# Four feed-forward layers with sparse and stick-breaking attention over 512 tokens

A Trainium2 kernel in raw Bass, and a series of changes to it. Each change is traced through the code, then its result is given.

The weights are streamed as 359 units through four slots: the sync engine loads unit u into `raw[u % NSLOT]`, ScalarE rounds it into `w_hi`, a subtraction forms the remainder `w_lo`, and the tensor engine adds three matmuls per tile (hi·hi, hi·lo, lo·hi) into PSUM. The counts `raw_landed`, `hi_done`, `lo_done` and `unit_done` order these steps, and ScalarE rounds `AHEAD` = 2 units in front of the tensor engine. VectorE forms `w_lo` for units 0 to 3 in `first_rest`, and gpsimd forms the rest in `rest`. VectorE also keeps the running sum of squares, evacuates PSUM and updates the residual `X`, while ScalarE evaluates the activations. All cross-engine order comes from explicit semaphores.

## The inputs

The reference program's inputs, by name, type and shape:

~~~text
x: float32 [1, 512, 1024]
n1_g: float32 [1, 1024]
ffn1_w_in: float32 [1, 1024, 5632]
ffn1_w_out: float32 [1, 2816, 1024]
n2_g: float32 [1, 1024]
w_in: float32 [1, 1024, 4936]
rel_bias: float32 [1, 8, 257]
w_branch_a: float32 [1, 512, 1024]
w_branch_b: float32 [1, 512, 1024]
w_out: float32 [1, 1024, 1024]
n3_g: float32 [1, 1024]
ffn2_w_in: float32 [1, 1024, 5632]
ffn2_w_out: float32 [1, 2816, 1024]
nf_g: float32 [1024]
l0_ff1_norm_2: float32 [1024]
l0_ff1_w_in_2: float32 [1024, 5632]
l0_ff1_w_out_2: float32 [2816, 1024]
l0_mix_norm_2: float32 [1024]
l0_sb_w_qkv_2: float32 [1024, 3072]
l0_sb_q_norm_2: float32 [64]
l0_sb_k_norm_2: float32 [64]
l0_sb_w_o_2: float32 [1024, 1024]
l0_ff2_norm_2: float32 [1024]
l0_ff2_w_in_2: float32 [1024, 5632]
l0_ff2_w_out_2: float32 [2816, 1024]
l1_ff1_norm_2: float32 [1024]
l1_ff1_w_in_2: float32 [1024, 5632]
l1_ff1_w_out_2: float32 [2816, 1024]
l1_mix_norm_2: float32 [1024]
l1_lru_w_in_2: float32 [1024, 2048]
l1_lru_conv_w_2: float32 [4, 1024]
l1_lru_conv_b_2: float32 [1024]
l1_lru_w_r_2: float32 [16, 64, 64]
l1_lru_b_r_2: float32 [1024]
l1_lru_w_i_2: float32 [16, 64, 64]
l1_lru_b_i_2: float32 [1024]
l1_lru_lambda_2: float32 [1024]
l1_lru_w_o_2: float32 [1024, 1024]
l1_ff2_norm_2: float32 [1024]
l1_ff2_w_in_2: float32 [1024, 5632]
l1_ff2_w_out_2: float32 [2816, 1024]
~~~

## The kernel

This version passes the check below. Parts that the changes do not touch are left out, as marked.

~~~python
from contextlib import ExitStack
import numpy as np
import concourse.bass as bass
from concourse import mybir
F32, F32R, BF16 = mybir.dt.float32, mybir.dt.float32r, mybir.dt.bfloat16
ACT, ALU = mybir.ActivationFunctionType, mybir.AluOpType
P = 128
TOK = 512
D = 1024
DT = D // P
FT = 2816 // P
QT = TOK // P
HD = 64
HEADS = 8
SB_HEADS = 16
CHUNK = 64
TOPK = min(256, TOK // 4)
EPS = 1e-6
NSLOT = 4
WARM = 16
AHEAD = 2
UK = 8
DOWN = [(0, 8), (8, 16), (16, FT)]
UP_UNITS, DOWN_UNITS = 2 * FT, len(DOWN) * DT
PROJ_UNITS, GATE_UNITS, QKV_UNITS, OUT_UNITS = 23, 3 * DT, 3 * DT, DT
FFN_UNITS = UP_UNITS + DOWN_UNITS
U_FFN1 = 0
U_PROJ = U_FFN1 + FFN_UNITS
U_GATE = U_PROJ + PROJ_UNITS
U_OUT = U_GATE + GATE_UNITS
U_FFN2 = U_OUT + OUT_UNITS
U_FFN3 = U_FFN2 + FFN_UNITS
U_QKV = U_FFN3 + FFN_UNITS
U_SBO = U_QKV + QKV_UNITS
U_FFN4 = U_SBO + OUT_UNITS
UNITS = U_FFN4 + FFN_UNITS
FFN_BASE = [U_FFN1, U_FFN2, U_FFN3, U_FFN4]
FFN_RES, MIX_RES = [0, 2, 3, 5], [1, 4]
S_START, S_FFN1, S_MIX1, S_FINAL, S_FFN3, S_MIX2 = range(6)
T_START, T_FFN1, T_MIX1, T_FINAL, T_FFN3, T_MIX2 = range(6)
G_FINAL = 6
FFN_STAT = [S_START, S_MIX1, S_FINAL, S_MIX2]
FFN_INPUT = [T_START, T_MIX1, T_FINAL, T_MIX2]
KI, QI, KB, VB, QB, QA, KA, VA = range(8)
PROJ = [(KI, 0)] + [(QI, t) for t in range(4)] + [(what, t) for t in range(4) for what in (QA, KA, VA)] + [
    (KB, 0), (VB, 0), (QB, 0), (QB, 1), (QB, 2), (QB, 3)]
PROJ_ALONE = 8
ROPE = [n for n, (what, _) in enumerate(PROJ) if what in (KI, QI, KB, QB)]
VALUES = [n for n, (what, _) in enumerate(PROJ) if what in (VA, VB)]
QUERY = (QI, QB, QA)
STORED = {KI: 0, QI: 1, QA: 5, KA: 9, VA: 13, KB: 17, VB: 18, QB: 19}
AGAIN = (U_GATE + NSLOT - 1) // NSLOT * NSLOT
QUARTER = HD // 8
PARTNER = [*range(QUARTER, 2 * QUARTER), *range(QUARTER), *range(2 * QUARTER, 32)]
INDEX = [(t, i) for t in range(4) for i in range(1, QT)]
INDEX_AT = [(2, 7), (3, 2), (3, 6), (4, 2), (4, 6), (5, 2), (5, 5), (6, 1), (6, 4), (6, 7), (7, 2), (7, 5)]
ROUNDS = TOPK // 8
TOP_EACH = 2
STEPS = [(0, i, c) for c in range(4) for i in range(QT)] + [(1, i, c) for i in range(QT) for c in range(4)]
HALF = len(STEPS) // 2
HEADS_OF = [[(2 * c, 2 * c + 1) for c in range(4)], [(c, 4 + (c ^ 1)) for c in range(4)]]
GROUPS = 2 * QT
LAST_STEP = len(STEPS) + 1
BETWEEN = len(PROJ) - PROJ_ALONE + 2 * DT
def filled(t):
    first = (len(PROJ) - PROJ_ALONE) * UK
    if t < 0:
        return 0
    if t < 2 * HALF:
        return first * (t + 1) // (2 * HALF)
    return first + 2 * DT * UK * (t + 1 - 2 * HALF) // (2 * (LAST_STEP + 1 - HALF))
STARTS = [next(t for t in range(2 * LAST_STEP + 2) if filled(t) > UK * n) for n in range(BETWEEN)]
ENDS = [next(t for t in range(2 * LAST_STEP + 2) if filled(t) >= UK * (n + 1)) for n in range(BETWEEN)]
def turned_in(m):
    first = [PROJ_ALONE - 1] if m == 0 else []
    return first + [PROJ_ALONE + n for n in range(len(PROJ) - PROJ_ALONE)
                    if (ENDS[n] + 2) // 2 == m and PROJ_ALONE + n in VALUES]
FAR = -1e30
OUTSIDE = -3.0e38
TAKEN = -3.2e38
TAKEN_BELOW = -3.1e38
def program(nc, weights, consts, consts_b, ropes, rel, gain_cols, head_gains, x, out):
    with ExitStack() as ctx:
        build(nc, ctx, weights, consts, consts_b, ropes, rel, gain_cols, head_gains, x, out)
def build(nc, ctx, weights, consts, consts_b, ropes, rel, gain_cols, head_gains, x, out):
    size = {F32: 4, F32R: 4, BF16: 2}
    fixed = [(nc.sbuf_base + 63) // 64 * 64]
    def place(name, shape, dt=F32, where=fixed):
        tensor = nc.alloc_sbuf_tensor_at(name, shape, dt, offset=where[0])
        where[0] += (int(np.prod(shape[1:])) * size[dt] + 31) // 32 * 32
        assert where[0] <= nc.sbuf_usable_end
        return tensor
# ... lines 93 to 103 left out
    X = place("x_sb", [P, DT, TOK])
# ... lines 105 to 114 left out
    mean_head_r, minus_upto_r, minus_ones_r = (const_r[:, n, :] for n in range(3))
    region = (fixed[0] + 511) // 512 * 512
    at = [region]
    h_hi = place("h_hi", [P, FT, TOK], F32R, at)
    h_lo = place("h_lo", [P, FT, TOK], F32R, at)
    scratch = place("scratch", [P, 7, TOK], F32, at)
    at = [region]
    first_squares = place("first_squares", [P, DT, TOK], F32, at)
    to_round = place("to_round", [P, 3, P], F32, at)
    zeros = place("zeros", [P, TOK], BF16, at)
    at = [region]
    qa = place("qa", [P, 2, TOK], F32, at)
    ka = place("ka", [P, 2, TOK], F32, at)
    va = place("va", [P, 2, QT, P], F32, at)
    bias = place("bias", [P, HEADS, TOK], F32, at)
    rope = place("rope", [P, 2, TOK], F32, at)
    qb = place("qb", [P, 4, TOK], F32, at)
    kb = place("kb", [P, TOK], F32, at)
    vb = place("vb", [P, QT, P], F32, at)
# ... lines 134 to 150 left out
    def gate(j):
        return gates[:, (j + 12) % 16, :]
    width = [TOK - P * j for j in range(QT)]
    col = [0, width[0], width[0] + width[1] + width[3], width[0] + width[1]]
    SBW = sum(width)
# ... lines 156 to 162 left out
    sp = [place(f"sp_{part}", [P, SBW], F32R, at) for part in ("hi", "lo")]
    sb_w = [place(f"sb_w_{part}", [P, SBW], F32R, at) for part in ("hi", "lo")]
    qk_sq = [[place(f"q_sq_{part}", [P, TOK], F32R, at) for part in ("hi", "lo")]]
    assert at[0] <= region + 2 * FT * TOK * 4
    at = [region + 2 * FT * TOK * 4 + 2 * TOK * 4]
    qk_sq += [[place(f"k_sq_{part}", [P, TOK], F32R, at) for part in ("hi", "lo")]]
    PS = ctx.enter_context(nc.psum_tensor("ps", [P, 8, TOK], F32))
    ps_flat = PS[:, :, :].rearrange("p b n -> p (b n)")
    names = """hi_done lo_done unit_done consts_in to_round_in gains_in head_gains_in rope_in bias_in cols_ready
        x_updated x_normed sq_done zeros_made ssq_zeroed ssq_done ms_done rms_done rstd_ready
        sq2_done ssq2_zeroed ssq2_done ms2_done r1_made m2_scaled rms2_done r2_made
        xn_hi_done xn_lo_done gate_scaled silu_done up_scaled h_made h_hi_done h_lo_done
        tables_scaled plain_made rope_sined rope_cosed rope_turned rope_added
        wi_made ki_twice wt_turned wt_copied v_made v_turned v_copied
        idx_done relu_done idx_added score_ready top_found top_taken mask_ready bias_ready
        s_done s_biased p_made inv_made p_normed p_turned pt_copied pv_done o_hi_done
        o_lo_done gate_in gate_sig branch_gated merged m_hi_done m_lo_done
        qk_made qk_sq_done qk_sq_hi qk_sq_split qk_ms qk_ln qk_inv qk_normed qk_hi qk_split sv_made sv_turned sv_hi sv_split so_main
        z_done abs_done e_done l_done sp_done sp_hi_done sp_split cum_done
        w_done w_hi_done w_split sb_pv so_hi_done so_lo_done stored""".split()
    S = {name: ctx.enter_context(nc.semaphore(name)) for name in names}
    raw_landed = [ctx.enter_context(nc.semaphore(f"raw_landed{s}")) for s in range(NSLOT)]
    x_landed = [ctx.enter_context(nc.semaphore(f"x_landed{k}")) for k in range(DT // 2)]
    def evacuated_1(n):
        what, t = PROJ[n]
        if n in ROPE:
            return S["rope_cosed"], ROPE.index(n) + 1
        if n in VALUES:
            return S["v_made"], VALUES.index(n) + 1
        return S["plain_made"], 2 * t + 1 + (what == KA)
    def evacuated_between(n):
        if n < len(PROJ) - PROJ_ALONE:
            return evacuated_1(PROJ_ALONE + n)
        return S["gate_in"], n + PROJ_ALONE - len(PROJ) + 1
    def unit_between(n):
        return U_PROJ + PROJ_ALONE + n
    def evacuated_2(n):
        t, c = divmod(n, 3)
        return (S["sv_made"], t + 1) if c == 2 else (S["qk_made"], 2 * t + c + 1)
    block = ctx.enter_context(nc.Block())
    @block.sync
    def _(sp):
        def load(u, s):
            sp.dma_start(raw[s][:, :, :], weights[u]).then_inc(raw_landed[s], 16)
        def load_next(turn, s):
            sp.wait_ge(S["lo_done"], NSLOT * turn + (s + 1 - NSLOT))
            load(NSLOT * turn + s, s)
        load(0, 0)
        sp.dma_start(gains[:, :, :], gain_cols).then_inc(S["gains_in"], 16)
        for k in range(0, DT, 2):
            sp.dma_start(X[:, k:k + 2, :], x[:, k:k + 2, :]).then_inc(x_landed[k // 2], 16)
        load(1, 1)
        load(2, 2)
        sp.dma_start(const[:, :, :], consts[:, 0:2]).then_inc(S["consts_in"], 16)
        sp.dma_start(to_round[:, :, :], consts[:, 3:6]).then_inc(S["to_round_in"], 16)
        sp.dma_start(const_b[:, :, :], consts_b).then_inc(S["consts_in"], 16)
        load(3, 3)
        sp.dma_start(head_gain[:, 0:2], head_gains).then_inc(S["head_gains_in"], 16)
        with sp.Fori(1, U_PROJ // NSLOT) as it:
            for s in range(NSLOT):
                load_next(it, s)
        for n, (what, t) in enumerate(PROJ):
            sp.wait_ge(S["lo_done"], U_PROJ + n + 1 - NSLOT)
            s = (U_PROJ + n) % NSLOT
            sp.dma_start(raw[s][:, :, :], weights[U_PROJ + STORED[what] + t]).then_inc(raw_landed[s], 16)
        for u in range(U_GATE, AGAIN):
            sp.wait_ge(S["lo_done"], u + 1 - NSLOT)
            load(u, u % NSLOT)
        with sp.Fori(AGAIN // NSLOT, UNITS // NSLOT) as it:
# ... lines 232 to 235 left out
        for n in range(DT):
            sp.wait_ge(S["x_updated"], DT * FFN_RES[3] + n + 1)
            sp.dma_start(out[:, n, :], X[:, n, :]).then_inc(S["stored"], 16)
        sp.wait_ge(S["stored"], 16 * DT)
    @block.gpsimd
    def _(pool):
        def rest(turn, s):
            pool.wait_ge(S["hi_done"], NSLOT * turn + (s + 1))
            nc.gpsimd.tensor_tensor(w_lo[s][:, :, :], raw[s][:, :, :], w_hi[s][:, :, :].bitcast(F32),
                                    ALU.subtract).then_inc(S["lo_done"], 1)
        pool.wait_ge(S["lo_done"], NSLOT)
        with pool.Fori(1, UNITS // NSLOT) as it:
            for s in range(NSLOT):
                rest(it, s)
        for s in range(UNITS % NSLOT):
            rest(UNITS // NSLOT, s)
    @block.tensor
    def _(pe):
        def unit(u, s, outs, tiles, before=None, start=True, stop=True, part=None):
            k0, k1 = part or (0, len(tiles))
            if k0 == 0:
                pe.wait_ge(S["lo_done"], u + 1)
            for k in range(k0, k1):
                hi, lo = tiles[k]
                if before:
                    before(k)
                opens = start and (k == 0 or outs[k] != outs[k - 1])
                ends = stop and (k == len(tiles) - 1 or outs[k] != outs[k + 1])
                to = PS[:, outs[k], :]
                pe.matmul(to, w_hi[s][:, k, :], hi, start=opens, stop=False)
                pe.matmul(to, w_hi[s][:, k, :], lo, start=False, stop=False)
                last = pe.matmul(to, w_lo[s][:, k, :], hi, start=False, stop=ends)
            if k1 == len(tiles):
                last.then_inc(S["unit_done"], 1)
        xn = [(xn_hi[:, k, :], xn_lo[:, k, :]) for k in range(DT)]
        def mean_square(stat):
            pe.wait_ge(S["ssq_done"], DT * (stat + 1))
            pe.matmul(PS[:, mean_bank(stat), :], mean_all, ssq[:, :], start=True, stop=True)\
              .then_inc(S["ms_done"], 1)
        def first_unit_waits(t, stat):
            def before(k):
                if k == DT - 1 and stat != S_START:
                    mean_square(stat)
                    if stat == S_FINAL:
                        pe.wait_ge(S["ssq2_done"], DT)
                        pe.matmul(PS[:, 5, :], mean_all, scratch[:, 0, :], start=True, stop=True)\
                          .then_inc(S["ms2_done"], 1)
                pe.wait_ge(S["xn_lo_done"], DT * t + k + 1)
            return before
        def bank_left(residuals, bank):
            pe.wait_ge(S["x_updated"], DT * (residuals - 1) + DT - 3 + bank)
        def ffn_up(n):
            def tile(F, j, before=None):
                u = FFN_BASE[n] + 2 * F
                for g in range(2):
                    if n and isinstance(F, int):
                        bank_left(FFN_RES[n], 2 * j + g)
                    unit(u + g, (FFN_BASE[n] + 2 * j + g) % NSLOT, [2 * j + g] * UK, xn, before if g == 0 else None)
            def first_mean(k):
                if k == 4:
                    pe.wait_ge(S["consts_in"], 32)
                    mean_square(S_START)
            tile(0, 0, first_unit_waits(FFN_INPUT[n], FFN_STAT[n]))
            tile(1, 1, first_mean if n == 0 else None)
            with pe.Fori(1, FT // 2) as it:
                for j in range(2):
                    pe.wait_ge(S["h_made"], 2 * it + (FT * n + j - 1))
                    tile(2 * it + j, j)
        def residual(u0, kinds, tiles, ready, freed, freed0):
            def body(it):
                for j in range(4):
                    pe.wait_ge(freed, 4 * it + (freed0 + j - 3))
                    for c, (k0, k1) in enumerate(kinds):
                        n_u = 4 * len(kinds)
# ... lines 310 to 315 left out
        def ffn_down(n):
            def ready(k):
                if k == 0:
                    pe.wait_ge(S["h_lo_done"], FT * n + FT - 1)
                if k == FT - 1:
                    pe.wait_ge(S["h_lo_done"], FT * n + FT)
            pe.wait_ge(S["h_made"], FT * n + FT - 1)
            freed, freed0 = (S["x_updated"], DT * FFN_RES[n]) if n else (S["ssq_done"], DT * S_FFN1)
            residual(FFN_BASE[n] + UP_UNITS, DOWN,
                     [(h_hi[:, k, :], h_lo[:, k, :]) for k in range(FT)], ready, freed, freed0)
        def index_scores(p):
# ... lines 327 to 332 left out
            for a in range(2):
                rows = slice(HD * a, HD * a + HD)
                pe.matmul(PS[:, 4 + a, 0:P * (i + 1)], qi[rows, t, P * i:P * (i + 1)],
                          ki[rows, 0:P * (i + 1)], start=True, stop=True).then_inc(S["idx_done"], 1)
        def projection_1():
            for n in range(PROJ_ALONE):
                if n < 4:
                    bank_left(FFN_RES[0] + 1, n)
                if n >= 4:
                    pe.wait_ge(*evacuated_1(n - 4))
                u = U_PROJ + n
                for k in range(UK):
                    unit(u, u % NSLOT, [n % 4] * UK, xn, first_unit_waits(T_FFN1, S_FFN1) if n == 0 else None,
                         part=(k, k + 1))
                    if (n, k) == (2, 0):
                        pe.wait_ge(S["wi_made"], 1)
                        for i in range(QT):
                            last = pe.transpose(PS[:, 6, 8 * i:8 * i + 8],
                                                scratch[HD:HD + HEADS, 6, P * i:P * (i + 1)],
                                                ident[HD:HD + HEADS, HD:HD + HEADS])
                        last.then_inc(S["wt_turned"], 1)
                    if (n, k) in INDEX_AT:
                        index_scores(INDEX_AT.index((n, k)))
        def turn_values_1(n):
            v = VALUES.index(n)
            pe.wait_ge(S["v_made"], v + 1)
            for i in range(QT):
                last = pe.transpose(PS[:, 7, P * i:P * (i + 1)], v_flat[:, P * i:P * (i + 1)], ident)
            last.then_inc(S["v_turned"], 1)
        def between(t):
            for g in range(filled(t - 1), filled(t)):
# ... lines 364 to 394 left out
        def weigh_values(n):
# ... lines 396 to 402 left out
            for j in range(i + 1):
                for a in range(2):
# ... lines 405 to 408 left out
                    last = pe.matmul(PS[to, group % 2, at:at + P], v, p_t[:, a, P * j:P * (j + 1)],
                                     start=(j == 0), stop=(j == i))
            last.then_inc(S["pv_done"], 1)
        def attention_1():
            pe.wait_ge(S["relu_done"], 2 * len(INDEX))
# ... lines 414 to 430 left out
            def last_group(k):
                if k == 4:
                    pe.wait_ge(S["o_lo_done"], GROUPS)
# ... lines 434 to 439 left out
        def mixer_out_1():
            pe.wait_ge(S["gate_in"], 2 * DT)
            pe.wait_ge(S["merged"], DT - 1)
            residual(U_OUT, [(0, DT)], [(m_hi[:, k, :], m_lo[:, k, :]) for k in range(DT)],
                     lambda k: pe.wait_ge(S["m_lo_done"], k + 1), S["x_updated"], DT * MIX_RES[0])
        def project(k0, k1):
            for g in range(k0, k1):
# ... lines 447 to 449 left out
                unit(U_QKV + n, (U_QKV + n) % NSLOT, [4 + n % 2] * UK, xn,
                     first_unit_waits(T_FFN3, S_FFN3) if n == 0 else None, part=(k, k + 1))
        def head_mean_square(t, c):
            pe.wait_ge(S["qk_sq_split"], 2 * t + c + 1)
            if t == 0 and c == 0:
                pe.wait_ge(S["rms_done"], S_FFN3 + 1)
            if t and c == 0:
                pe.wait_ge(S["sv_split"], 2 * t)
# ... lines 458 to 462 left out
        def turn_values(t):
            pe.wait_ge(S["sv_made"], t + 1)
            pe.wait_ge(S["qk_ln"], 2 * t + 1)
            for i in range(QT):
                last = pe.transpose(PS[:, 6, P * i:P * (i + 1)], scratch[:, 6, P * i:P * (i + 1)], ident)
            last.then_inc(S["sv_turned"], 1)
        def three(out, a, b, start):
            pe.matmul(out, a[0], b[0], start=start, stop=False, skip_group_check=True)
            pe.matmul(out, a[0], b[1], start=False, stop=False, skip_group_check=True)
            return pe.matmul(out, a[1], b[0], start=False, stop=True, skip_group_check=True)
        def stick_scores(h):
            r, b = HD * (h % 2), h // 2 % 2
            pe.wait_ge(S["qk_split"], 2 * (h // 2) + 2)
            if h == 0:
                pe.wait_ge(S["x_updated"], DT * (FFN_RES[2] + 1))
            else:
                pe.wait_ge(S["w_done"], h)
# ... lines 480 to 482 left out
                      [q[r:r + HD, b, P * j:TOK] for q in sb_q], j < 3)
            for j in (0, 2):
                pe.matmul(ps_flat[:, col[j]:col[j] + P], ident_b, far_b,
                          start=False, stop=True, skip_group_check=True)
            apart = col[3] - col[1]
            two = ps_flat[:, col[1]:col[1] + 2 * apart].rearrange("p (b n) -> p b n", n=apart)[:, :, 0:P]
            pe.matmul(two, ident_b, far_b.unsqueeze(1).broadcast_to([P, 2, P]),
                      start=False, stop=True, skip_group_check=True).then_inc(S["z_done"], 1)
        def cumulate(h):
            within = [(j, j) for j in range(QT)]
            across = [(j, k) for j in range(QT) for k in range(j + 1, QT)]
            for part, ready, pairs in ((sp[0], S["sp_hi_done"], within + across),
                                       (sp[1], S["sp_split"], across + within)):
                pe.wait_ge(ready, h + 1)
                for j, k in pairs:
                    to = col[j] + P * (k - j)
                    last = pe.matmul(ps_flat[:, to:to + width[k]], (minus_upto_r if k == j else minus_ones_r),
                                     part[:, col[k]:col[k] + width[k]],
                                     start=False, stop=True, skip_group_check=True)
            last.then_inc(S["cum_done"], 1)
        def weigh(h):
            pe.wait_ge(S["w_split"], h + 1)
            pe.wait_ge(S["sv_split"], h + 1)
            if h:
                pe.wait_ge(S["so_lo_done"], h)
            for j in range(QT):
                for part in sb_w:
                    last = pe.matmul(PS[:, 3, P * j:TOK], sb_v[:, h // 2 % 2, h % 2, j, :],
                                     part[:, col[j]:col[j] + width[j]], start=(j == 0 and part is sb_w[0]),
                                     stop=True, skip_group_check=True)
            last.then_inc(S["sb_pv"], 1)
        so = [(so_hi[:, k, :], so_lo[:, k, :]) for k in range(DT)]
        def out_part(n, k0, k1):
            unit(U_SBO + n, (U_SBO + n) % NSLOT, [(n + 4) % 8] * DT, so,
                 lambda k: pe.wait_ge(S["so_lo_done"], 2 * k + 2), part=(k0, k1))
        def mixer_2():
            pairs = SB_HEADS // 2
# ... lines 520 to 524 left out
            for h in range(SB_HEADS):
# ... lines 526 to 529 left out
                if not odd:
# ... lines 531 to 535 left out
                    else:
                        pe.wait_ge(*evacuated_2(3 * pairs - 1))
                        out_part(1, 0, pairs - 2)
                        out_part(3, 0, 4)
# ... lines 540 to 544 left out
                else:
                    pe.wait_ge(S["sv_split"], 2 * pairs)
                    out_part(2, 0, pairs - 2)
                    out_part(0, pairs - 2, pairs - 1)
# ... lines 549 to 559 left out
                elif more:
                    out_part(0, 4, pairs - 2)
            for n in range(1, 4):
                out_part(n, pairs - 2, pairs - 1)
            weigh(SB_HEADS - 1)
            for n in range(4):
                out_part(n, pairs - 1, pairs)
            for n in range(4, DT):
                out_part(n, 0, DT)
        pe.wait_ge(S["zeros_made"], 1)
        for _ in range(WARM):
            pe.matmul(PS[:, 7, :], zeros[:, 0:P], zeros[:, :], start=True, stop=True)
        ffn_up(0)
        ffn_down(0)
        projection_1()
        attention_1()
        merge()
        mixer_out_1()
        ffn_up(1)
        ffn_down(1)
        ffn_up(2)
# ... lines 581 to 585 left out
    def _(act):
        def copy(dst, src):
            return nc.scalar.activation(dst, src, ACT.Copy)
        def round_weights(u, s, turn):
            act.wait_ge(raw_landed[s], 16 * turn + 16)
            if not (isinstance(u, int) and u < NSLOT):
                act.wait_ge(S["unit_done"], u + (1 - NSLOT))
            copy(w_hi[s][:, :, :], raw[s][:, :, :]).then_inc(S["hi_done"], 1)
        def ahead(u):
            if u + AHEAD < UNITS:
                round_weights(u + AHEAD, (u + AHEAD) % NSLOT, (u + AHEAD) // NSLOT)
        def ahead_in_loop(it, per, u0, j):
            v = u0 + j + AHEAD
            round_weights(per * it + v, v % NSLOT, (per // NSLOT) * it + v // NSLOT)
        def root_mean_square(stat):
            act.wait_ge(S["ms_done"], stat + 1)
            nc.scalar.activation(scratch[:, 6, :], PS[:, mean_bank(stat), :], ACT.Sqrt, bias=eps_col[:, 0:1])\
              .then_inc(S["rms_done"], 1)
            if stat == S_FINAL:
                act.wait_ge(S["m2_scaled"], 1)
                nc.scalar.activation(scratch[:, 5, :], scratch[:, 4, :], ACT.Sqrt, bias=eps_col[:, 0:1])\
                  .then_inc(S["rms2_done"], 1)
        def first_square(k):
            nc.scalar.activation(first_squares[:, k, :], X[:, k, :], ACT.Square).then_inc(S["sq_done"], 1)
        def square(k, b, stat, n_before):
            if not isinstance(n_before, int) or n_before >= 2:
                act.wait_ge(S["ssq_done"], n_before + (DT * stat - 1))
            nc.scalar.activation(scratch[:, 4 + b, :], X[:, k, :], ACT.Square).then_inc(S["sq_done"], 1)
            if stat == S_FINAL:
                act.wait_ge(S["ssq2_done"], n_before)
                nc.scalar.activation(scratch[:, 1, :], X[:, k, :], ACT.Square,
                                     scale=gains[:, G_FINAL, bass.ds(k, 1)]).then_inc(S["sq2_done"], 1)
        def round_input(k, t):
            nc.scalar.activation(xn_hi[:, k, :], X[:, k, :], ACT.Copy, scale=gains[:, t, bass.ds(k, 1)])\
              .then_inc(S["xn_hi_done"], 1)
        def ffn_up(n):
            def tile(F, j, first=False):
                u = FFN_BASE[n] + 2 * F if isinstance(F, int) else None
                if first:
                    if n:
                        ahead(u)
                    else:
                        ahead(u + 1)
                        ahead(u + 2)
                    root_mean_square(FFN_STAT[n])
                    if n:
                        ahead(u + 1)
                elif u is not None:
                    if u > 2:
                        ahead(u)
                    ahead(u + 1)
                f = FT * n + F if isinstance(F, int) else F + FT * n
                act.wait_ge(S["gate_scaled"], f + 1)
                nc.scalar.activation(scratch[:, j, :], scratch[:, j, :], ACT.Silu).then_inc(S["silu_done"], 1)
                act.wait_ge(S["h_made"], f + 1)
                copy(h_hi[:, F, :], scratch[:, 2 + j, :]).then_inc(S["h_hi_done"], 1)
            tile(0, 0, first=True)
            tile(1, 1)
            with act.Fori(1, FT // 2) as it:
                for j in range(2):
                    ahead_in_loop(it, 4, FFN_BASE[n], 2 * j)
                    ahead_in_loop(it, 4, FFN_BASE[n], 2 * j + 1)
                    tile(2 * it + j, j)
# ... lines 649 to 654 left out
        def tail(k, b, r, t, stat):
            act.wait_ge(S["x_updated"], k + (DT * r + 1))
            square(k, b, stat, k)
            round_input(k, t)
        def projection_1():
            act.wait_ge(S["unit_done"], U_PROJ)
            act.dma_start(rope[:, :, :], ropes).then_inc(S["rope_in"], 16)
            runs = bass.AP(rel.tensor, 1, [[1, P], [rel.shape[1], HEADS], [1, TOK]])
            act.dma_start(bias[:, :, :], runs).then_inc(S["bias_in"], 16)
            for n in range(PROJ_ALONE):
                ahead(U_PROJ + n)
                if n == 0:
                    root_mean_square(S_FFN1)
                if n == 1:
                    act.wait_ge(S["rope_added"], 1)
                    act.dma_start(ki[HD:P, :], ki[0:HD, :]).then_inc(S["ki_twice"], 16)
                for p in index_in(n):
                    t, i = INDEX[p]
                    if p >= 2:
                        act.wait_ge(S["idx_added"], 2 * p - 2)
                    for a in range(2):
                        act.wait_ge(S["idx_done"], 2 * p + a + 1)
                        nc.scalar.activation(scratch[:, 2 * (p % 2) + a, 0:P * (i + 1)],
                                             PS[:, 4 + a, 0:P * (i + 1)], ACT.Relu).then_inc(S["relu_done"], 1)
        def copy_values(n):
# ... lines 680 to 683 left out
            dst = vb[:, :, :] if v == 4 else va[:, v % 2, :, :]
            copy(dst, PS[:, 7, :].rearrange("p (i n) -> p i n", i=QT)).then_inc(S["v_copied"], 1)
        def round_group(g):
            act.wait_ge(S["pv_done"], 4 * g + 4)
# ... lines 688 to 693 left out
        def attention_1():
            for m in range(LAST_STEP + 1):
# ... lines 696 to 700 left out
                if m < len(STEPS):
                    W = P * (STEPS[m][1] + 1)
# ... lines 703 to 708 left out
                if 1 <= m <= len(STEPS):
                    W = P * (STEPS[m - 1][1] + 1)
# ... lines 711 to 718 left out
            def sigmoids(n):
                for j in (2 * n, 2 * n + 1):
                    act.wait_ge(S["gate_in"], j + 1)
                    nc.scalar.activation(gate(j), gate(j), ACT.Sigmoid).then_inc(S["gate_sig"], 1)
# ... lines 723 to 729 left out
        def mixer_2():
# ... lines 731 to 752 left out
            def round_out(h):
                r = HD * (h % 2)
                act.wait_ge(S["sb_pv"], h + 1)
                copy(so_hi[r:r + HD, h // 2, :], PS[r:r + HD, 3, :]).then_inc(S["so_hi_done"], 1)
# ... lines 757 to 766 left out
            for h in range(SB_HEADS):
# ... lines 768 to 770 left out
                if h:
                    act.wait_ge(S["w_split"], h)
                nc.scalar.activation(sb_e[:, :], ps_flat[:, 0:SBW], ACT.Abs).then_inc(S["abs_done"], 1)
                act.wait_ge(S["abs_done"], h + 1)
                nc.scalar.activation(sb_e[:, :], sb_e[:, :], ACT.Exp, scale=-1.0).then_inc(S["e_done"], 1)
# ... lines 776 to 787 left out
                act.wait_ge(S["cum_done"], h + 1)
                nc.scalar.activation(sb_e[:, :], ps_flat[:, 0:SBW], ACT.Exp).then_inc(S["w_done"], 1)
                if not odd and more:
                    head_rms(t + 1, 0)
                for n in rounded_behind(h):
                    ahead(U_QKV + n - AHEAD)
            round_out(SB_HEADS - 1)
            for k in range(DT):
                if k + 2 < DT:
                    ahead(U_SBO + k + 2)
                tail(k, k % 2, MIX_RES[1], T_MIX2, S_MIX2)
        round_weights(0, 0, 0)
        act.wait_ge(S["gains_in"], 16)
        for k in range(DT):
            act.wait_ge(x_landed[k // 2], 16)
            round_input(k, T_START)
        round_weights(1, 1, 0)
        for k in range(DT):
            if k == 4:
                round_weights(2, 2, 0)
            first_square(k)
        act.wait_ge(S["cols_ready"], 2)
        ffn_up(0)
        residual(FFN_BASE[0] + UP_UNITS, len(DOWN), FFN_RES[0], T_FFN1, S_FFN1)
        projection_1()
        attention_1()
        merge()
        residual(U_OUT, 1, MIX_RES[0], T_MIX1, S_MIX1)
        ffn_up(1)
# ... lines 817 to 824 left out
    def _(dve):
        def multiply(dst, p, q):
            return nc.vector.tensor_tensor(dst, p, q, ALU.mult)
        def scale_two(dst, p, scalar, q):
            return nc.vector.scalar_tensor_tensor(dst, p, scalar, q, ALU.mult, ALU.mult)
        def reciprocal_rms(stat):
            dve.wait_ge(S["rms_done"], stat + 1)
            nc.vector.reciprocal(rstd[:, :], scratch[:, 6, :]).then_inc(S["rstd_ready"], 1)
            dve.wait_ge(S["rstd_ready"], stat + 1)
        def zero_ssq(stat):
            nc.vector.memset(ssq[:, :], 0.0).then_inc(S["ssq_zeroed"], 1)
            dve.wait_ge(S["ssq_zeroed"], stat + 1)
        def tail(k, b, t, stat):
            add_square(k, scratch[:, 4 + b, :], stat)
            split_input(k, t)
        def add_square(k, squares, stat):
            dve.wait_ge(S["sq_done"], k + (DT * stat + 1))
            if not (isinstance(k, int) and k + stat == 0):
                dve.wait_ge(S["ssq_done"], k + DT * stat)
            nc.vector.tensor_tensor(ssq[:, :], ssq[:, :], squares, ALU.add).then_inc(S["ssq_done"], 1)
            if stat == S_FINAL:
                dve.wait_ge(S["sq2_done"], k + 1)
                nc.vector.tensor_tensor(scratch[:, 0, :], scratch[:, 0, :], scratch[:, 1, :], ALU.add)\
                    .then_inc(S["ssq2_done"], 1)
        def split_input(k, t):
            dve.wait_ge(S["xn_hi_done"], k + (DT * t + 1))
            nc.vector.scalar_tensor_tensor(xn_lo[:, k, :], X[:, k, :], gains[:, t, bass.ds(k, 1)],
                                           xn_hi[:, k, :].bitcast(F32), ALU.mult, ALU.subtract)\
                .then_inc(S["xn_lo_done"], 1)
        def ffn_up(n):
            def tile(F, j):
                u, f = 2 * F + FFN_BASE[n], F + FT * n
                dve.wait_ge(S["unit_done"], u + 1)
                multiply(scratch[:, j, :], PS[:, 2 * j, :], rstd[:, :]).then_inc(S["gate_scaled"], 1)
                dve.wait_ge(S["unit_done"], u + 2)
                multiply(scratch[:, 2 + j, :], PS[:, 2 * j + 1, :], rstd[:, :]).then_inc(S["up_scaled"], 1)
                dve.wait_ge(S["silu_done"], f + 1)
                dve.wait_ge(S["up_scaled"], f + 1)
                multiply(scratch[:, 2 + j, :], scratch[:, 2 + j, :], scratch[:, j, :]).then_inc(S["h_made"], 1)
                dve.wait_ge(S["h_hi_done"], f + 1)
                nc.vector.tensor_tensor(h_lo[:, F, :], scratch[:, 2 + j, :], h_hi[:, F, :].bitcast(F32),
                                        ALU.subtract).then_inc(S["h_lo_done"], 1)
            if n == 2:
                final_norms()
            else:
                reciprocal_rms(FFN_STAT[n])
            for j in range(2):
                tile(j, j)
            if n == 2:
                for k in range(DT):
                    scale_two(X[:, k, :], X[:, k, :], gains[:, G_FINAL, k:k + 1], scratch[:, 6, :])\
                        .then_inc(S["x_normed"], 1)
                dve.wait_ge(S["x_normed"], DT)
            with dve.Fori(1, FT // 2) as it:
                for j in range(2):
                    tile(2 * it + j, j)
        def final_norms():
            dve.wait_ge(S["rms_done"], S_FINAL + 1)
            nc.vector.reciprocal(scratch[:, 6, :], scratch[:, 6, :]).then_inc(S["r1_made"], 1)
            dve.wait_ge(S["r1_made"], 1)
# ... lines 885 to 902 left out
        def update(k, bank, units, factor, r, t, stat, b):
            dve.wait_ge(S["unit_done"], units)
            nc.vector.scalar_tensor_tensor(X[:, k, :], PS[:, bank, :], factor, X[:, k, :],
                                           ALU.mult, ALU.add).then_inc(S["x_updated"], 1)
            if stat is not None:
                dve.wait_ge(S["x_updated"], k + (DT * r + 1))
                tail(k, b, t, stat)
        def evacuate(dst, bank, factor):
            if factor == 1.0:
                return multiply(dst, PS[:, bank, :], rstd[:, :])
            return scale_two(dst, PS[:, bank, :], factor, rstd[:, :])
# ... lines 914 to 950 left out
        def projection_1():
            reciprocal_rms(S_FFN1)
            nc.vector.memset(mask[0][:, :], 0.0).then_inc(S["mask_ready"], 1)
            dve.wait_ge(S["rope_in"], 16)
            for n in range(2):
                multiply(rope[:, n, :], rope[:, n, :], rstd[:, :]).then_inc(S["tables_scaled"], 1)
            dve.wait_ge(S["mask_ready"], 1)
            nc.vector.memset(mask[0][0:CHUNK, CHUNK:P], FAR).then_inc(S["mask_ready"], 1)
            dve.wait_ge(S["bias_in"], 16)
            nc.vector.memset(bias[0:CHUNK, :, 0:CHUNK], FAR).then_inc(S["bias_ready"], 1)
            for n in range(PROJ_ALONE):
                if n:
                    evacuate_1(n - 1)
                if n == 2:
                    dve.wait_ge(S["wt_turned"], 1)
                    nc.vector.tensor_copy(w_tok, PS[:, 6, 0:32]).then_inc(S["wt_copied"], 1)
                for p in index_in(n):
                    add_index(p)
            evacuate_1(PROJ_ALONE - 1)
        def add_index(p):
            t, i = INDEX[p]
            W = P * (i + 1)
# ... lines 973 to 1009 left out
        def add_bias(m):
            br, i, c = STEPS[m]
            W = P * (i + 1)
# ... lines 1013 to 1024 left out
        def normalise(m):
            W = P * (STEPS[m][1] + 1)
# ... lines 1027 to 1078 left out
        def mixer_2():
# ... lines 1080 to 1089 left out
            def split_squares(t, c):
                dve.wait_ge(S["qk_sq_hi"], 2 * t + c + 1)
                nc.vector.tensor_tensor(qk_sq[c][1][:, :], scratch[:, 4 + c, :], qk_sq[c][0][:, :].bitcast(F32),
                                        ALU.subtract).then_inc(S["qk_sq_split"], 1)
            def head_norm(t, c):
                dve.wait_ge(S["qk_inv"], 2 * t + c + 1)
# ... lines 1096 to 1101 left out
                dve.wait_ge(S["qk_hi"], 2 * t + c + 1)
                nc.vector.tensor_tensor(lo, full, hi.bitcast(F32), ALU.subtract).then_inc(S["qk_split"], 1)
            def split_values(t):
                dve.wait_ge(S["sv_hi"], 2 * t + 2)
# ... lines 1106 to 1111 left out
            def split_out(h):
# ... lines 1113 to 1116 left out
                nc.vector.tensor_tensor(lo, PS[r:r + HD, 3, :], so_hi[r:r + HD, h // 2, :].bitcast(F32),
                                        ALU.subtract).then_inc(S["so_main"], 1)
                dve.wait_ge(S["so_main"], h + 1)
                nc.vector.tensor_tensor(lo, PS[other:other + HD, 3, :], lo.bitcast(F32), ALU.add)\
                    .then_inc(S["so_lo_done"], 1)
            reciprocal_rms(S_FFN3)
            dve.wait_ge(S["cols_ready"], 3)
            make(0, 0)
            make(0, 1)
# ... lines 1126 to 1131 left out
            for h in range(SB_HEADS):
# ... lines 1133 to 1140 left out
                if h:
                    dve.wait_ge(S["cum_done"], h)
                nc.vector.tensor_copy(sp[0][:, :], sb_e[:, :]).then_inc(S["sp_hi_done"], 1)
                dve.wait_ge(S["sp_hi_done"], h + 1)
                nc.vector.tensor_tensor(sp[1][:, :], sb_e[:, :], sp[0][:, :].bitcast(F32), ALU.subtract)\
                    .then_inc(S["sp_split"], 1)
                if not odd:
                    split_values(t)
# ... lines 1149 to 1164 left out
                if h:
                    split_out(h - 1)
            split_out(SB_HEADS - 1)
            for k in range(4):
                update(k, (k + 4) % 8, U_SBO + k + 1, 1.0, MIX_RES[1], T_MIX2, None, k % 2)
            for k in range(4):
                tail(k, k % 2, T_MIX2, S_MIX2)
            for k in range(4, DT):
                update(k, (k + 4) % 8, U_SBO + k + 1, 1.0, MIX_RES[1], T_MIX2, S_MIX2, k % 2)
        nc.vector.memset(zeros[:, :], 0.0).then_inc(S["zeros_made"], 1)
        nc.vector.memset(eps_col[:, :], EPS).then_inc(S["cols_ready"], 1)
        nc.vector.memset(one_col[:, :], 1.0).then_inc(S["cols_ready"], 1)
        zero_ssq(S_START)
        def first_rest(u):
            dve.wait_ge(S["hi_done"], u + 1)
            nc.vector.tensor_tensor(w_lo[u][:, :, :], raw[u][:, :, :], w_hi[u][:, :, :].bitcast(F32), ALU.subtract)\
                .then_inc(S["lo_done"], 1)
        first_rest(0)
        dve.wait_ge(S["gains_in"], 16)
        for k in range(DT):
            split_input(k, T_START)
        first_rest(1)
        for k in range(DT):
            if k == 4:
                first_rest(2)
            add_square(k, first_squares[:, k, :], S_START)
        first_rest(3)
        dve.wait_ge(S["to_round_in"], 16)
        nc.vector.tensor_copy(const_r[:, :, :], to_round[:, :, :])
        dve.wait_ge(S["head_gains_in"], 16)
        nc.vector.tensor_scalar(head_gain[:, 2:3], head_gain[:, 0:1], HD ** -0.5, None, ALU.mult)
        multiply(gains[:, T_FINAL, :], gains[:, T_FINAL, :], gains[:, G_FINAL, :])
        nc.vector.tensor_copy(head_gain[:, 3:4], head_gain[:, 1:2]).then_inc(S["cols_ready"], 1)
        ffn_up(0)
        residual(FFN_BASE[0] + UP_UNITS, len(DOWN), 0.5, FFN_RES[0], T_FFN1, S_FFN1)
        projection_1()
# ... lines 1201 to 1210 left out
def mean_bank(stat):
    return 7 if stat == S_FFN3 else 4
# ... lines 1213 to 1220 left out
def index_in(n):
    return [p for p, (unit, _) in enumerate(INDEX_AT) if unit == n]
def _units(w, width=P):
    k, n = w.shape
    return w.reshape(k // P, P, n // P, P).transpose(2, 1, 0, 3)
def _ffn_units(w_in, w_out):
    up = _units(w_in).reshape(2, FT, P, UK, P).transpose(1, 0, 2, 3, 4).reshape(UP_UNITS, P, UK, P)
    down = np.pad(_units(w_out), ((0, 0), (0, 0), (0, len(DOWN) * UK - FT), (0, 0)))
    down = down.reshape(DT, P, len(DOWN), UK, P).transpose(0, 2, 1, 3, 4).reshape(DOWN_UNITS, P, UK, P)
    return [up, down]
# ... lines 1231 to 1258 left out
def kernel(**inputs):
# ... lines 1260 to 1287 left out
    args = [nc.dram_tensor(name, v.shape, mybir.dt.from_np(v.dtype), kind="ExternalInput").ap()
            for name, v in arrays.items()]
    args.append(nc.dram_tensor("out_t", (P, DT, TOK), F32, kind="ExternalOutput").ap())
# ... lines 1291 to 1295 left out
~~~

## The check

Each version is built for the chip and then run in the instruction-level simulator with its race detector on. The run must end, and the outputs must be finite and agree with the reference within bounds. A version can fail by a data race (a PSUM bank conflict among them), a semaphore race, a deadlock, NaN or inf, wrong values, a read of memory that it has not written, or a refusal by the build. The simulator fills memory that was never written with NaN and refuses most reads of bytes that still belong to an earlier tile.

## Change 1, to the kernel above

~~~diff
--- before.py
+++ after.py
@@ -17,7 +17,6 @@
 TOPK = min(256, TOK // 4)
 EPS = 1e-6
 NSLOT = 4
-WARM = 16
 AHEAD = 2
 UK = 8
 DOWN = [(0, 8), (8, 16), (16, FT)]
@@ -121,7 +120,6 @@
     at = [region]
     first_squares = place("first_squares", [P, DT, TOK], F32, at)
     to_round = place("to_round", [P, 3, P], F32, at)
-    zeros = place("zeros", [P, TOK], BF16, at)
     at = [region]
     qa = place("qa", [P, 2, TOK], F32, at)
     ka = place("ka", [P, 2, TOK], F32, at)
@@ -169,7 +167,7 @@
     PS = ctx.enter_context(nc.psum_tensor("ps", [P, 8, TOK], F32))
     ps_flat = PS[:, :, :].rearrange("p b n -> p (b n)")
     names = """hi_done lo_done unit_done consts_in to_round_in gains_in head_gains_in rope_in bias_in cols_ready
-        x_updated x_normed sq_done zeros_made ssq_zeroed ssq_done ms_done rms_done rstd_ready
+        x_updated x_normed sq_done ssq_zeroed ssq_done ms_done rms_done rstd_ready
         sq2_done ssq2_zeroed ssq2_done ms2_done r1_made m2_scaled rms2_done r2_made
         xn_hi_done xn_lo_done gate_scaled silu_done up_scaled h_made h_hi_done h_lo_done
         tables_scaled plain_made rope_sined rope_cosed rope_turned rope_added
@@ -182,7 +180,7 @@
         w_done w_hi_done w_split sb_pv so_hi_done so_lo_done stored""".split()
     S = {name: ctx.enter_context(nc.semaphore(name)) for name in names}
     raw_landed = [ctx.enter_context(nc.semaphore(f"raw_landed{s}")) for s in range(NSLOT)]
-    x_landed = [ctx.enter_context(nc.semaphore(f"x_landed{k}")) for k in range(DT // 2)]
+    x_landed = [ctx.enter_context(nc.semaphore(f"x_landed{k}")) for k in range(DT)]
     def evacuated_1(n):
         what, t = PROJ[n]
         if n in ROPE:
@@ -209,9 +207,10 @@
             load(NSLOT * turn + s, s)
         load(0, 0)
         sp.dma_start(gains[:, :, :], gain_cols).then_inc(S["gains_in"], 16)
-        for k in range(0, DT, 2):
-            sp.dma_start(X[:, k:k + 2, :], x[:, k:k + 2, :]).then_inc(x_landed[k // 2], 16)
-        load(1, 1)
+        for k in range(DT):
+            sp.dma_start(X[:, k, :], x[:, k, :]).then_inc(x_landed[k], 16)
+            if k == 5:
+                load(1, 1)
         load(2, 2)
         sp.dma_start(const[:, :, :], consts[:, 0:2]).then_inc(S["consts_in"], 16)
         sp.dma_start(to_round[:, :, :], consts[:, 3:6]).then_inc(S["to_round_in"], 16)
@@ -243,8 +242,7 @@
             pool.wait_ge(S["hi_done"], NSLOT * turn + (s + 1))
             nc.gpsimd.tensor_tensor(w_lo[s][:, :, :], raw[s][:, :, :], w_hi[s][:, :, :].bitcast(F32),
                                     ALU.subtract).then_inc(S["lo_done"], 1)
-        pool.wait_ge(S["lo_done"], NSLOT)
-        with pool.Fori(1, UNITS // NSLOT) as it:
+        with pool.Fori(0, UNITS // NSLOT) as it:
             for s in range(NSLOT):
                 rest(it, s)
         for s in range(UNITS % NSLOT):
@@ -292,7 +290,7 @@
                         bank_left(FFN_RES[n], 2 * j + g)
                     unit(u + g, (FFN_BASE[n] + 2 * j + g) % NSLOT, [2 * j + g] * UK, xn, before if g == 0 else None)
             def first_mean(k):
-                if k == 4:
+                if k == 1:
                     pe.wait_ge(S["consts_in"], 32)
                     mean_square(S_START)
             tile(0, 0, first_unit_waits(FFN_INPUT[n], FFN_STAT[n]))
@@ -566,9 +564,6 @@
                 out_part(n, pairs - 1, pairs)
             for n in range(4, DT):
                 out_part(n, 0, DT)
-        pe.wait_ge(S["zeros_made"], 1)
-        for _ in range(WARM):
-            pe.matmul(PS[:, 7, :], zeros[:, 0:P], zeros[:, :], start=True, stop=True)
         ffn_up(0)
         ffn_down(0)
         projection_1()
@@ -622,17 +617,14 @@
             def tile(F, j, first=False):
                 u = FFN_BASE[n] + 2 * F if isinstance(F, int) else None
                 if first:
-                    if n:
-                        ahead(u)
-                    else:
+                    ahead(u)
+                    if n == 0:
                         ahead(u + 1)
-                        ahead(u + 2)
                     root_mean_square(FFN_STAT[n])
                     if n:
                         ahead(u + 1)
                 elif u is not None:
-                    if u > 2:
-                        ahead(u)
+                    ahead(u)
                     ahead(u + 1)
                 f = FT * n + F if isinstance(F, int) else F + FT * n
                 act.wait_ge(S["gate_scaled"], f + 1)
@@ -797,14 +789,14 @@
                     ahead(U_SBO + k + 2)
                 tail(k, k % 2, MIX_RES[1], T_MIX2, S_MIX2)
         round_weights(0, 0, 0)
-        act.wait_ge(S["gains_in"], 16)
         for k in range(DT):
-            act.wait_ge(x_landed[k // 2], 16)
+            act.wait_ge(x_landed[k], 16)
+            if k == 0:
+                act.wait_ge(S["gains_in"], 16)
             round_input(k, T_START)
-        round_weights(1, 1, 0)
+            if k == 5:
+                round_weights(1, 1, 0)
         for k in range(DT):
-            if k == 4:
-                round_weights(2, 2, 0)
             first_square(k)
         act.wait_ge(S["cols_ready"], 2)
         ffn_up(0)
@@ -1171,24 +1163,17 @@
                 tail(k, k % 2, T_MIX2, S_MIX2)
             for k in range(4, DT):
                 update(k, (k + 4) % 8, U_SBO + k + 1, 1.0, MIX_RES[1], T_MIX2, S_MIX2, k % 2)
-        nc.vector.memset(zeros[:, :], 0.0).then_inc(S["zeros_made"], 1)
         nc.vector.memset(eps_col[:, :], EPS).then_inc(S["cols_ready"], 1)
         nc.vector.memset(one_col[:, :], 1.0).then_inc(S["cols_ready"], 1)
         zero_ssq(S_START)
-        def first_rest(u):
-            dve.wait_ge(S["hi_done"], u + 1)
-            nc.vector.tensor_tensor(w_lo[u][:, :, :], raw[u][:, :, :], w_hi[u][:, :, :].bitcast(F32), ALU.subtract)\
-                .then_inc(S["lo_done"], 1)
-        first_rest(0)
         dve.wait_ge(S["gains_in"], 16)
         for k in range(DT):
             split_input(k, T_START)
-        first_rest(1)
         for k in range(DT):
-            if k == 4:
-                first_rest(2)
             add_square(k, first_squares[:, k, :], S_START)
-        first_rest(3)
+        dve.wait_ge(S["ssq_done"], 8)
+        nc.vector.tensor_tensor_scan(rstd[:, ::-1], ssq[:, ::-1], ssq[:, ::-1], 0.0, ALU.add, ALU.bypass).then_inc(S["cols_ready"], 1)
+        dve.wait_ge(S["cols_ready"], 3)
         dve.wait_ge(S["to_round_in"], 16)
         nc.vector.tensor_copy(const_r[:, :, :], to_round[:, :, :])
         dve.wait_ge(S["head_gains_in"], 16)
~~~

The change drops the warm-up matmuls, loads `X` tile by tile, moves the first four `w_lo` subtractions to gpsimd, reorders early roundings, and adds a scan into `rstd`. Two things are to be checked: whether each `hi_done` count awaited in `rest` from turn 0 means that slot's `w_hi` is rounded, and whether waits on `cols_ready` still cover their writes after the extra increment.

ScalarE rounds unit 0, then unit 1 behind `round_input(5, T_START)`. In `ffn_up(0)` the first tile calls `ahead(0)` and `ahead(1)`, units 2 and 3; `tile(1, 1)` has u = 2 and rounds 4 and 5; the loop's first pass rounds 6 to 9. So `hi_done` reaches u + 1 with unit u, which is what `rest` awaits from turn 0 on. Units below 4 need no `unit_done`, and unit 4 awaits 1, so slot 0 has been read before it is rewritten. Units 0 to 2 are rounded before `root_mean_square` waits for `ms_done`, whose matmul lies in unit 2, so no circle forms. Each `x_landed[k]` has its own load.

`cols_ready` runs 1 and 2 for the memsets, 3 for the scan, 4 for the `head_gain` copy. ScalarE's wait for 2 still covers `eps_col` and `one_col`. The wait for 3 in `mixer_2` is now met by the scan and no longer covers the copy, but the copy lies far earlier on the same queue, and VectorE's own wait for `rstd_ready` in `reciprocal_rms(S_START)`, a count raised by a VectorE instruction behind the copy, covers it. The scan's `rstd` is overwritten by `reciprocal_rms(S_START)` before use.

Verdict: it passes the check.

Result: the version passed the check.

## Change 2, on top of change 1

~~~diff
--- before.py
+++ after.py
@@ -624,7 +624,8 @@
                     if n:
                         ahead(u + 1)
                 elif u is not None:
-                    ahead(u)
+                    if u > 2:
+                        ahead(u)
                     ahead(u + 1)
                 f = FT * n + F if isinstance(F, int) else F + FT * n
                 act.wait_ge(S["gate_scaled"], f + 1)
@@ -1171,9 +1172,6 @@
             split_input(k, T_START)
         for k in range(DT):
             add_square(k, first_squares[:, k, :], S_START)
-        dve.wait_ge(S["ssq_done"], 8)
-        nc.vector.tensor_tensor_scan(rstd[:, ::-1], ssq[:, ::-1], ssq[:, ::-1], 0.0, ALU.add, ALU.bypass).then_inc(S["cols_ready"], 1)
-        dve.wait_ge(S["cols_ready"], 3)
         dve.wait_ge(S["to_round_in"], 16)
         nc.vector.tensor_copy(const_r[:, :, :], to_round[:, :, :])
         dve.wait_ge(S["head_gains_in"], 16)
~~~

The change puts the `ahead(u)` call of the non-first `tile` in ScalarE's `ffn_up` under `u > 2`, and removes the scan into `rstd` with its `cols_ready` increment and waits. Two things are to be checked: whether `round_weights` still runs once for every unit in order, so that `hi_done` matches the slots `rest` reads, and whether `cols_ready` still reaches each awaited count.

In `ffn_up(0)` the first tile rounds units 2 and 3. `tile(1, 1)` has u = 2, so `if u > 2` skips `ahead(2)`, which is unit 4, and `ahead(3)` rounds unit 5. Nothing else rounds unit 4. From there each increment of `hi_done` comes from one unit later: count u + 1 belongs to unit u + 1. Unit 4 itself is multiplied with unit 0's `w_hi[0]`, a wrong split, but values are compared only after the run ends.

The lag of one closes a circle in the second mixer, where `U_SBO` = 283. `out_part(3, 0, 4)` is unit 286 and waits for `lo_done` 287. Gpsimd's `rest` for it waits for `hi_done` 287, which now needs unit 287. ScalarE rounds unit 287 as `ahead(U_SBO + k + 2)` at k = 0, behind `round_out(SB_HEADS - 1)`, which waits for `sb_pv` 16. That count comes from `weigh(SB_HEADS - 1)`, behind `out_part(3, 0, 4)` on the tensor engine.

`cols_ready` is in order: 1 and 2 from the memsets, 3 from the `head_gain` copy, against waits for 2 and 3. The three engines wait on each other, and ScalarE may already stop at the `round_out` of an earlier head.

Verdict: it deadlocks.

Result: the version deadlocked.

~~~text
DeadlockException: Deadlock detected!
simulate(): machine quiescent with 8 timeline(s) still parked — deadlock:
  Core 0: PL waits for ACT, ACT waits for PE, PE waits for PL.
  The program has branches, so an instruction said to be still to come may never run.
  Core 0: PL is stuck at I-319 (TensorTensor, kernel.py:243): hi_done (Sem100) is 286 and must be >= 287. ACT I-8468 (Activation, kernel.py:583) would add 1, but comes 10 instructions after I-8450, where ACT is stuck; 35 more instructions would add to it.
  Core 0: ACT is stuck at I-8450 (Activation, kernel.py:583): sb_pv (Sem197) is 13 and must be >= 14. PE I-5618 (Matmult, kernel.py:508) would add 1, but comes 21 instructions after I-5592, where PE is stuck; 2 more instructions would add to it.
[cut]
~~~

## Change 3, on top of change 1

~~~diff
--- before.py
+++ after.py
@@ -17,6 +17,7 @@
 TOPK = min(256, TOK // 4)
 EPS = 1e-6
 NSLOT = 4
+WARM = 16
 AHEAD = 2
 UK = 8
 DOWN = [(0, 8), (8, 16), (16, FT)]
@@ -120,6 +121,7 @@
     at = [region]
     first_squares = place("first_squares", [P, DT, TOK], F32, at)
     to_round = place("to_round", [P, 3, P], F32, at)
+    zeros = place("zeros", [P, TOK], BF16, at)
     at = [region]
     qa = place("qa", [P, 2, TOK], F32, at)
     ka = place("ka", [P, 2, TOK], F32, at)
@@ -167,7 +169,7 @@
     PS = ctx.enter_context(nc.psum_tensor("ps", [P, 8, TOK], F32))
     ps_flat = PS[:, :, :].rearrange("p b n -> p (b n)")
     names = """hi_done lo_done unit_done consts_in to_round_in gains_in head_gains_in rope_in bias_in cols_ready
-        x_updated x_normed sq_done ssq_zeroed ssq_done ms_done rms_done rstd_ready
+        x_updated x_normed sq_done zeros_made ssq_zeroed ssq_done ms_done rms_done rstd_ready
         sq2_done ssq2_zeroed ssq2_done ms2_done r1_made m2_scaled rms2_done r2_made
         xn_hi_done xn_lo_done gate_scaled silu_done up_scaled h_made h_hi_done h_lo_done
         tables_scaled plain_made rope_sined rope_cosed rope_turned rope_added
@@ -487,16 +489,14 @@
             pe.matmul(two, ident_b, far_b.unsqueeze(1).broadcast_to([P, 2, P]),
                       start=False, stop=True, skip_group_check=True).then_inc(S["z_done"], 1)
         def cumulate(h):
-            within = [(j, j) for j in range(QT)]
-            across = [(j, k) for j in range(QT) for k in range(j + 1, QT)]
-            for part, ready, pairs in ((sp[0], S["sp_hi_done"], within + across),
-                                       (sp[1], S["sp_split"], across + within)):
+            for part, ready in ((sp[0], S["sp_hi_done"]), (sp[1], S["sp_split"])):
                 pe.wait_ge(ready, h + 1)
-                for j, k in pairs:
-                    to = col[j] + P * (k - j)
-                    last = pe.matmul(ps_flat[:, to:to + width[k]], (minus_upto_r if k == j else minus_ones_r),
-                                     part[:, col[k]:col[k] + width[k]],
-                                     start=False, stop=True, skip_group_check=True)
+                for j in range(QT):
+                    for k in range(j, QT):
+                        to = col[j] + P * (k - j)
+                        last = pe.matmul(ps_flat[:, to:to + width[k]], (minus_upto_r if k == j else minus_ones_r),
+                                         part[:, col[k]:col[k] + width[k]],
+                                         start=False, stop=True, skip_group_check=True)
             last.then_inc(S["cum_done"], 1)
         def weigh(h):
             pe.wait_ge(S["w_split"], h + 1)
@@ -564,6 +564,9 @@
                 out_part(n, pairs - 1, pairs)
             for n in range(4, DT):
                 out_part(n, 0, DT)
+        pe.wait_ge(S["zeros_made"], 1)
+        for _ in range(WARM):
+            pe.matmul(PS[:, 7, :], zeros[:, 0:P], zeros[:, :], start=True, stop=True)
         ffn_up(0)
         ffn_down(0)
         projection_1()
@@ -617,14 +620,17 @@
             def tile(F, j, first=False):
                 u = FFN_BASE[n] + 2 * F if isinstance(F, int) else None
                 if first:
-                    ahead(u)
-                    if n == 0:
+                    if n:
+                        ahead(u)
+                    else:
                         ahead(u + 1)
+                        ahead(u + 2)
                     root_mean_square(FFN_STAT[n])
                     if n:
                         ahead(u + 1)
                 elif u is not None:
-                    ahead(u)
+                    if u > 2:
+                        ahead(u)
                     ahead(u + 1)
                 f = FT * n + F if isinstance(F, int) else F + FT * n
                 act.wait_ge(S["gate_scaled"], f + 1)
@@ -1171,9 +1177,6 @@
             split_input(k, T_START)
         for k in range(DT):
             add_square(k, first_squares[:, k, :], S_START)
-        dve.wait_ge(S["ssq_done"], 8)
-        nc.vector.tensor_tensor_scan(rstd[:, ::-1], ssq[:, ::-1], ssq[:, ::-1], 0.0, ALU.add, ALU.bypass).then_inc(S["cols_ready"], 1)
-        dve.wait_ge(S["cols_ready"], 3)
         dve.wait_ge(S["to_round_in"], 16)
         nc.vector.tensor_copy(const_r[:, :, :], to_round[:, :, :])
         dve.wait_ge(S["head_gains_in"], 16)
~~~

The change brings back the warm-up matmuls on `zeros`, alters which units ScalarE's `ffn_up` rounds first, makes `cumulate` use one loop order for both parts, and removes the scan into `rstd`. Two things are to be checked: whether `zeros` is written and `zeros_made` raised before the tensor engine's wait, and whether `round_weights` covers every unit once, in `hi_done` order.

The change restores the placement of `zeros`, the name `zeros_made` and the tensor engine's `pe.wait_ge(S["zeros_made"], 1)`. VectorE's start still begins with the memset of `eps_col`; no line writes `zeros` or increments `zeros_made`. The tensor engine parks before its first matmul and would hang the kernel.

ScalarE runs on, though. It rounds units 0 and 1 around the `round_input` calls, passes `cols_ready` 2 and enters `ffn_up(0)`. There n = 0 takes the `else` arm: `ahead(u + 1)` and `ahead(u + 2)` are units 3 and 4. The `round_weights(2, 2, 0)` that this order needs is absent from the version it starts from, so unit 2 is never rounded. Unit 3 has u < `NSLOT`, needs no `unit_done`, and raises `hi_done` to 3.

Gpsimd's `rest(0, 2)` waits for exactly 3, takes unit 3's increment for unit 2's, and subtracts `w_hi[2]`, which nothing has written. This comes before the hang shows, because this subtraction needs nothing from the tensor engine and a deadlock requires every engine to be parked. The new loop order in `cumulate` plays no part.

Verdict: it reads memory that it has not written, or goes out of bounds.

Result: the version read memory that it had not written, or went out of bounds.

~~~text
RuntimeError: Attempt to read data for sbuf tensor w_hi2_64 (id: 21) accessed memory that's uninitialized
~~~
